# A change to a kernel

A Trainium2 kernel in raw Bass. Each change is traced through the code before it is run; then its result is given, and at the end why.

## The inputs

From the reference program:

~~~python
D_MODEL = 1024
BATCH = 1
SEQ = 512
DEPTH = 1
GRID_W = 64
MIX_WIDTH = D_MODEL
NA_HEADS = 8
NA_WIDTH = MIX_WIDTH // 2
NA_HEAD_DIM = NA_WIDTH // NA_HEADS
NA_WIN_ROWS = 8
NA_WIN_COLS = 16
HG_HEADS = 4
HG_WIDTH = MIX_WIDTH // 4
HG_VAL_DIM = HG_WIDTH // HG_HEADS
HG_KEY_DIM = 64
HG_KWIDTH = HG_HEADS * HG_KEY_DIM
HG_CHUNK = 64
MEM_TOKENS = 256
MEM_HEADS = 4
MEM_WIDTH = MIX_WIDTH // 4
MEM_HEAD_DIM = MEM_WIDTH // MEM_HEADS
IN_SPLITS = (NA_WIDTH, NA_WIDTH, NA_WIDTH,
             HG_KWIDTH, HG_KWIDTH, HG_KWIDTH,
             HG_WIDTH, HG_WIDTH,
             MEM_WIDTH)
IN_WIDTH = sum(IN_SPLITS)
PEER_HEADS = 8
PEER_NKEYS = 128
PEER_TOPK = 16
PEER_QDIM = 256
N_EXPERTS = PEER_NKEYS * PEER_NKEYS
PEER_BLOCK = 128
RMS_EPS = 1e-6
kernel_name = 'hybrid_natten_hgrn2_memxattn_peer_encoder'
_drawn_inputs = setup_inputs
def setup_inputs(seed: int = 0) -> dict:
    key = jax.random.key(seed)
    ks = jax.random.split(key, 16)
    nrm = lambda k, shape, scale: jax.random.normal(k, shape, jnp.float32) * scale
    return {
        'x': nrm(ks[0], (BATCH, SEQ, D_MODEL), 1.0),
        'mem': nrm(ks[1], (BATCH, MEM_TOKENS, D_MODEL), 1.0),
        'attn_norm_g': 1.0 + nrm(ks[2], (DEPTH, D_MODEL), 0.02),
        'w_in': nrm(ks[3], (DEPTH, D_MODEL, IN_WIDTH), D_MODEL ** -0.5),
        'na_rpb': nrm(ks[4], (DEPTH, NA_HEADS, 2 * NA_WIN_ROWS - 1, 2 * NA_WIN_COLS - 1), 0.1),
        'hg_lower_bound': nrm(ks[5], (2, DEPTH + 1, HG_KWIDTH), 0.1),
        'hg_out_norm_g': 1.0 + nrm(ks[6], (DEPTH, HG_WIDTH), 0.02),
        'mem_norm_g': 1.0 + nrm(ks[7], (DEPTH, D_MODEL), 0.02),
        'w_mem_kv': nrm(ks[8], (DEPTH, D_MODEL, 2 * MEM_WIDTH), D_MODEL ** -0.5),
        'w_out': nrm(ks[9], (DEPTH, MIX_WIDTH, D_MODEL), MIX_WIDTH ** -0.5),
        'ffn_norm_g': 1.0 + nrm(ks[10], (DEPTH, D_MODEL), 0.02),
        'peer_w_query': nrm(ks[11], (DEPTH, D_MODEL, PEER_HEADS * PEER_QDIM), D_MODEL ** -0.5),
        'peer_sub_keys': nrm(ks[12], (DEPTH, PEER_HEADS, 2, PEER_NKEYS, PEER_QDIM // 2), (PEER_QDIM // 2) ** -0.5),
        'peer_u': nrm(ks[13], (DEPTH, N_EXPERTS, D_MODEL), D_MODEL ** -0.5),
        'peer_v': nrm(ks[14], (DEPTH, N_EXPERTS, D_MODEL), 0.5),
        'final_norm_g': 1.0 + nrm(ks[15], (D_MODEL,), 0.02),
    }
def setup_inputs(seed=0):
    import zlib
    import numpy as np
    out = dict(_drawn_inputs(seed))
    spreads = {}
    factors = {'hg_out_norm_g': 13.135,
     'mem_norm_g': 5.814,
     'final_norm_g': 8.187,
     'na_rpb': 6.743,
     'ffn_norm_g': 3.519}
    for name, (base, spread) in spreads.items():
        noise = np.random.default_rng([zlib.crc32(name.encode()), seed]).standard_normal(out[name].shape)
        drawn = base * np.exp(spread * noise) if base else spread * noise
        out[name] = __import__('jax').numpy.asarray(drawn.astype(out[name].dtype))
    for name, factor in factors.items():
        out[name] = (out[name] * factor).astype(out[name].dtype)
    return out
~~~

## The kernel

This version passes the check below. Parts that the changes do not touch are left out, as marked.

~~~python
from contextlib import ExitStack
import numpy as np
import concourse.bass as bass
from concourse import mybir
F32 = mybir.dt.float32
F32R = mybir.dt.float32r
U32 = mybir.dt.uint32
ALU = mybir.AluOpType
ACT = mybir.ActivationFunctionType
AX = mybir.AxisListType
P = 128
T, D, MEM = 512, 1024, 256
NT, KD, MT = T // P, D // P, MEM // P
# ... lines 14 to 16 left out
NA_HEADS, MEM_HEADS, HG_HEADS, HD = 8, 4, 4, 64
WIN = 16
MAXK = 3 * P
RING_SLOTS = 4
# ... lines 21 to 26 left out
HPS = 2
# ... lines 28 to 31 left out
BANK = 512
# ... lines 33 to 46 left out
        self.sem, self.n = sem, 0
# ... lines 48 to 90 left out
def weight_order():
    order = []
    for job in mix_jobs():
        kind, a, b, _ = job
# ... lines 95 to 122 left out
def build_mix(nc, dram, keep, psum):
    jobs = mix_jobs()
    at = {job[:3]: n for n, job in enumerate(jobs)}
# ... lines 126 to 128 left out
    HALVES = 3
# ... lines 130 to 134 left out
    keep["spare"] = keep["joint"].enter_context(nc.sbuf_tensor("spare", [P, D], F32))
    with ExitStack() as ctx:
        def sb(name, shape, dt=F32):
            return ctx.enter_context(nc.sbuf_tensor(name, shape, dt))
        def sem(name):
            return ctx.enter_context(nc.semaphore(name))
        ident, hg_out = keep["ident"], keep["hg_out"]
        naq, nak, nav = keep["naq"], keep["nak"], keep["nav"]
        mq, mk, mv = keep["mq"], keep["mk"], keep["mv"]
# ... lines 144 to 238 left out
        def await_slot(eng, h):
            if h >= HALVES:
                p, second = divmod(h - HALVES, 2)
                if second:
                    eng.wait_ge(pe_done, at[z_jobs[p]] + 1)
                else:
                    eng.wait_ge(s_half, p + 1)
# ... lines 246 to 249 left out
        def _(sp):
# ... lines 251 to 254 left out
            for n, (kind, ct) in enumerate(weights):
# ... lines 256 to 262 left out
                if n == MASKS_AT:
                    sp.wait_ge(pe_done, at[("hT", KD - 1, 0)] + 1)
                    for g, of, start in mask_parts():
                        sp.dma_start(keep["spare"][:, start:start + of.stop - of.start],
                                     dram["window_masks"][:, g, of]).then_inc(s_mask, 16)
            bias = bias_table(keep)
# ... lines 269 to 283 left out
        def _(act):
# ... lines 285 to 292 left out
            act.activation(std[:, 0:NT], ss[:, 0:NT], ACT.Sqrt, bias=eps[:, 0:1], scale=1.0 / D).then_inc(s_std, 1)
            act.wait_ge(s_mem, 16 * MT)
# ... lines 295 to 297 left out
            act.wait_ge(s_sq, NT + MT + 1)
            act.activation(std[:, NT:], ss[:, NT:], ACT.Sqrt, bias=eps[:, 0:1], scale=1.0 / D).then_inc(s_std, 1)
# ... lines 300 to 302 left out
            def empty(key):
# ... lines 304 to 313 left out
                if kind == "iz":
                    if a:
                        act.wait_ge(pe_done, at[("iT", 0, 0)] + 1)
# ... lines 317 to 323 left out
                if kind in ("mq", "naq", "nak", "nav"):
                    if kind == "nav":
                        act.wait_ge(pe_done, at[("navT", a - 1, 0) if a else ("iT", 1, 0)] + 1)
# ... lines 327 to 371 left out
            for job in early_jobs:
                if job[0] == "hT":
                    k = job[1]
                    act.wait_ge(pe_done, at[job[:3]] + 1)
                    act.activation(h_hi[:, k, :], bank(at[job[:3]]), ACT.Identity, scale=gain_a[:, k:k + 1]).then_inc(s_hhi, 1)
# ... lines 377 to 405 left out
        def _(pool):
            pool.memset(arr[:, :, :, :, 0:1], 0.0).then_inc(s_scan, 1)
            def level_products(hp, lv):
                s = level_step(hp, lv)
                pool.wait_ge(s_exp, s + 1)
                if s >= RING:
                    pool.wait_ge(pe_done, at[("lev", (s - RING) % LEVELS, 2 * ((s - RING) // LEVELS) + 1)] + 1)
# ... lines 413 to 421 left out
            def far_queries(hp):
                pool.wait_ge(s_inter, 4 * (hp + 1))
                pool.wait_ge(s_ebt, 1)
                if hp:
                    pool.wait_ge(pe_done, at[("x", 1, NT - 1)] + 1)
# ... lines 427 to 459 left out
        def _(dve):
            dve.memset(eps[:], EPS).then_inc(s_rstd, 1)
            for part, rows in enumerate((range(NT), range(NT, NT + MT))):
                c = slice(rows[0], rows[-1] + 1)
                dve.wait_ge(s_std, part + 1)
                dve.reciprocal(rstd[:, c], std[:, c]).then_inc(s_rstd, 1)
                dve.wait_ge(s_rstd, part + 2)
# ... lines 467 to 475 left out
            def empty(key):
# ... lines 477 to 484 left out
                if kind == "mT":
                    dve.tensor_scalar(mT[:, a, :], src[:, 0:MEM], gain_m[:, a:a + 1], None, ALU.mult).then_inc(dve_ev, 1)
                if kind == "lev":
# ... lines 488 to 492 left out
                    if lv == 0:
                        if h >= 2:
                            dve.wait_ge(pe_done, at[("o", 0, 0)] + 1)
# ... lines 496 to 544 left out
            for job in jobs:
                split_next(rest_w, job)
                if job == next(j for j in jobs if j[0] == "e"):
                    dve.wait_ge(s_std, 3)
                    dve.tensor_scalar(lb1[:], lbt[:], 1.0, None, ALU.add).then_inc(s_lb, 1)
# ... lines 550 to 552 left out
                    dve.tensor_scalar(lb1[:], lb[:], -1.0, 1.0, ALU.mult, ALU.add).then_inc(s_lb, 1)
# ... lines 554 to 562 left out
                if job[:3] == ("iT", 1, 0):
                    await_emptied(dve, ("e", 1, 1))
                    dve.tensor_scalar(kk[:], kk[:], 1.0, None, ALU.add).then_inc(s_gate, 1)
# ... lines 566 to 569 left out
                    for d in range(2):
                        for hp in range(HPS):
                            dve.tensor_scalar(kk[:, d, hp, :], kk[:, d, hp, :], lb1[:, d, hp:hp + 1], lb[:, d, hp:hp + 1],
                                              ALU.mult, ALU.add).then_inc(s_gate, 1)
                    dve.wait_ge(s_gate, 6)
                    dve.wait_ge(s_lf, 1)
                    dve.tensor_scalar(kk[:], kk[:], -1.0, 1.0, ALU.mult, ALU.add).then_inc(s_k, 1)
                    dve.wait_ge(s_scan, 1)
                    for d in range(2):
                        for hp in range(HPS):
                            for n in range(NT):
                                seg = lf[:, d, hp, n * P:(n + 1) * P]
                                dve.tensor_tensor_scan(arr[:, d, hp, n, 1:P + 1], seg, seg, 0.0,
                                                       ALU.add, ALU.bypass).then_inc(s_scan, 1)
                    dve.wait_ge(s_k, 1)
                    dve.tensor_tensor(ksum[:], kk[:, 0, :, :], kk[:, 1, :, :], ALU.add).then_inc(s_ksum, 1)
# ... lines 586 to 594 left out
        def _(pe):
# ... lines 596 to 616 left out
            def run(n, key):
# ... lines 618 to 622 left out
                elif kind == "mT":
                    if a == 0:
                        pe.wait_ge(s_xn, NT + MT)
# ... lines 626 to 642 left out
                elif kind in ("navT", "iT"):
                    await_emptied(pe, ("nav" if kind == "navT" else "iz", a, 0))
# ... lines 645 to 675 left out
            def cross_pair(n, hp, m):
# ... lines 677 to 679 left out
                for t in others:
                    far = abs(t - m)
                    for side in range(2):
                        r = slice(HD * side, HD * side + HD)
# ... lines 684 to 695 left out
            first_z = at[("e", 0, 0)]
            for n, job in enumerate(jobs):
# ... lines 698 to 700 left out
                second = (job[0] == "lev" and job[2] % 2) or (job[0] == "x" and job[1] % 2)
                if second:
# ... lines 703 to 711 left out
                if job[:3] == ("mk", 0, 0):
# ... lines 713 to 715 left out
def build_attention(nc, dram, keep, psum):
    PAIRS_NA, PAIRS = NA_HEADS // 2, (NA_HEADS + MEM_HEADS) // 2
    STEPS = PAIRS * NT
    UNITS = 2 * STEPS
    S_SLOTS, T_SLOTS, T_LAG, V_LAG = 6, 4, 4, 3
    MID, EDGE = MAXK, 2 * P
# ... lines 722 to 727 stand in the diff
        def sem(name):
            return ctx.enter_context(nc.semaphore(name))
        ident, x_sb, hg_out = keep["ident"], keep["x"], keep["hg_out"]
        h2hi, h2lo = keep["h2hi"], keep["h2lo"]
        naq, nak, nav = keep["naq"], keep["nak"], keep["nav"]
# ... lines 733 to 739 stand in the diff
        nmax = small[:, 0, :]
# ... lines 741 to 747 stand in the diff
        eps = sb("eps2", [P, 1])
        warm = sb("warm", [P, 1])
        gain = sb("gain_f", [P, KD])
        s_x = sem("x_again")
        s_in, s_wo, s_u0 = sem("gain_in"), sem("wout_in"), sem("u_first_in")
        s_score, s_max, s_exp, s_inv, s_prob = (sem("score"), sem("nmax_ready"),
                                                          sem("exp_done"), sem("inv_ready"), sem("prob_ready"))
        s_turned, s_probT, s_pv, s_out, s_bm = (sem("turned"), sem("probT_ready"), sem("pv"), sem("mix_ready"),
                                                sem("bm_ready"))
# ... lines 757 to 769 stand in the diff
        def is_na(u):
            return unit(u)[0] < PAIRS_NA
        def width(u):
            return P * len(unit(u)[3])
        def rows(side):
            return slice(side * HD, side * HD + HD)
        def score_bank(u):
            return (0, 1, PROJ_BANK, PROJ_BANK + 1)[u % 4] if u < 2 * PAIRS else u % 2
        def score_user(u):
            return max((v for v in range(u) if score_bank(v) == score_bank(u)), default=None)
# ... lines 780 to 785 left out
        def _(sp):
# ... lines 787 to 789 left out
                    sp.dma_start(gain[:], dram["ffn_norm_g"]).then_inc(s_in, 16)
                    sp.dma_start(w_out[:], dram["w_out"].rearrange("(k p) n -> p k n", p=P)).then_inc(s_wo, 16)
            for n in range(USLOTS):
                sp.dma_start(keep["u_raw"][:, n, :, :], dram["peer_u"][n]).then_inc(s_u0, 16)
# ... lines 794 to 807 stand in the diff
            for kind in range(3):
                for h in range(2 if kind == 0 else 0, NA_HEADS):
                    masked_bias(pool, kind, h)
        def turned_h2(t, k):
            bank = TURN_BANK if t == NT - 1 and k >= 4 else H2_BANK
            return psum[:, bank, (k % 4) * P:(k % 4 + 1) * P]
        def h2_parts(eng, t, half):
            for k in range(4 * half, 4 * half + 4):
                src, c = turned_h2(t, k), slice(t * P, (t + 1) * P)
                if eng is nc.scalar:
                    if k % 4 == 0:
                        eng.wait_ge(s_hT, 2 * t + half + 1)
                    eng.activation(h2hi[:, k, c], src, ACT.Identity, scale=gain[:, k:k + 1]).then_inc(s_hi, 1)
                else:
                    if k % 4 == 0:
                        eng.wait_ge(s_hi, t * KD + 4 * (half + 1))
                    eng.scalar_tensor_tensor(h2lo[:, k, c], src, gain[:, k:k + 1], h2hi[:, k, c].bitcast(F32),
                                             ALU.mult, ALU.subtract).then_inc(s_lo, 1)
        def parts_at(eng, c):
            for half in range(2):
                t = tile_at(c, TURN_AT + 1 + half)
                if t is not None:
                    h2_parts(eng, t, half)
        @block.scalar
        def _(act):
            def exps(u):
                w = width(u)
                act.wait_ge(s_max, u + 1)
                dst = prob[:, u % S_SLOTS, 0:w]
                if is_na(u):
                    act.activation(dst, dst, ACT.Exp, bias=nmax[:, u:u + 1], scale=-1.0,
                                   accum_out=total[:, u:u + 1]).then_inc(s_exp, 1)
                else:
                    act.wait_ge(s_turned, u - S_SLOTS + 1)
                    act.activation(dst, psum[:, score_bank(u), 0:w], ACT.Exp, bias=nmax[:, u:u + 1],
# ... lines 843 to 849 left out
            for c in range(STEPS + TURN_AT + 3):
# ... lines 851 to 861 left out
                for n in splits_at(c):
                    if n == 2:
                        act.wait_ge(s_pv, STEPS)
                    act.copy(u_hi_of(n), u_raw[:, n, :, :]).then_inc(s_uhi, 1)
                parts_at(act, c)
                t = tile_at(c, ADD_AT)
                if t is not None:
                    if t == 0:
                        act.wait_ge(s_bm, 3 * NA_HEADS)
                    act.wait_ge(s_x2, 2 * (t + 1) + 1)
                    act.activation(h2[:, t % 2, :], x_sb[:, t, :], ACT.Square, accum_out=ss[:, t:t + 1]).then_inc(s_sq, 1)
                    act.wait_ge(s_sq, t + 1)
                    act.activation(std[:, t:t + 1], ss[:, t:t + 1], ACT.Sqrt, bias=eps[:, 0:1], scale=1.0 / D).then_inc(s_std, 1)
        @block.vector
        def _(dve):
# ... lines 877 to 879 left out
            def scaled_max(u):
                pair, side, g, keys = unit(u)
                w = width(u)
                dve.wait_ge(s_score, u + 1)
                if pair < PAIRS_NA:
                    h = 2 * pair + side
# ... lines 886 to 892 stand in the diff
                    dve.tensor_reduce(nmax[:, u:u + 1], psum[:, score_bank(u), 0:w], AX.X, ALU.max,
                                      negate=True).then_inc(s_max, 1)
            def invert(u):
                dve.wait_ge(s_exp, u + 1)
                dve.reciprocal(inv[:, u:u + 1], total[:, u:u + 1]).then_inc(s_inv, 1)
            def normalise(u):
                w = width(u)
                dve.wait_ge(s_inv, u + 1)
                dve.tensor_scalar(prob[:, u % S_SLOTS, 0:w], prob[:, u % S_SLOTS, 0:w], inv[:, u:u + 1], None,
                                  ALU.mult).then_inc(s_prob, 1)
            def move_out(c):
                g, pair = divmod(c, PAIRS)
                dve.wait_ge(s_pv, c + 1)
                dve.tensor_copy(mixT[:, pair, g * P:(g + 1) * P],
                                psum[:, VALUE_BANK, 0:P]).then_inc(s_out, 1)
            for c in range(STEPS + TURN_AT + 3):
# ... lines 909 to 917 left out
                if t is not None:
                    if t == 0:
                        dve.wait_ge(s_x, 16 * NT)
                    for half in range(2):
                        wide = slice(half * BANK, (half + 1) * BANK)
                        dve.wait_ge(s_proj, 2 * t + half + 1)
                        dve.tensor_tensor(x_sb[:, t, wide], psum[:, PROJ_BANK + half, :], x_sb[:, t, wide],
                                          ALU.add).then_inc(s_x2, 1)
                for n in splits_at(c):
                    dve.wait_ge(s_uhi, n + 1)
                    dve.tensor_tensor(u_lo_of(n), u_raw[:, n, :, :], u_hi_of(n).bitcast(F32), ALU.subtract).then_inc(s_ulo, 1)
                t = tile_at(c, SCALE_AT)
                if t is not None:
# ... lines 931 to 933 left out
                    dve.tensor_scalar(h2[:, t % 2, :], x_sb[:, t, :], rstd[:, t:t + 1], None, ALU.mult).then_inc(s_h2, 1)
                parts_at(dve, c)
        @block.tensor
        def _(pe):
            def scores(u):
                pair, side, g, keys = unit(u)
# ... lines 940 to 947 left out
                pe.matmul(psum[:, score_bank(u), 0:w], q, k, start=True, stop=True).then_inc(s_score, 1)
# ... lines 949 to 956 left out
            def values(c):
                pair, _, g, keys = unit(2 * c)
# ... lines 959 to 973 left out
            def project(t, piece):
# ... lines 975 to 980 left out
                for k in PIECES[piece]:
                    if k in (4, 5):
                        src = hg_out[:, k - 4, :]
                    else:
                        pair = k if k < 4 else k - 2
                        pe.wait_ge(s_out, PAIRS * t + pair + 1)
# ... lines 987 to 993 left out
            def activations(n):
                pe.wait_ge(s_ulo, n + 1)
                pe.wait_ge(s_x2, 2 * NT + n)
                pe.wait_ge(s_lo, KD * (GATHERED // P))
                for k in range(KD):
                    for i, (a, b) in enumerate(((u_hi_of(n), h2hi), (u_hi_of(n), h2lo), (u_lo_of(n), h2hi))):
                        last = pe.matmul(psum[:, PROJ_BANK + n, 0:GATHERED], a[:, k, :], b[:, k, 0:GATHERED],
                                         start=(k == 0 and i == 0), stop=(k == KD - 1 and i == 2))
                last.then_inc(s_act, 1)
            def turn_h2(t, half):
# ... lines 1004 to 1008 left out
                for k in range(4 * half, 4 * half + 4):
                    last = pe.transpose(turned_h2(t, k), h2[:, t % 2, k * P:(k + 1) * P], ident[:])
# ... lines 1011 to 1029 left out
                        turn_h2(t, half)
            activations(1)
    keep["joint"].close()
def build_routing(nc, dram, keep, psum):
# ... lines 1034 to 1040 stand in the diff
        def sem(name):
            return ctx.enter_context(nc.semaphore(name))
        ident, chosen, acts = keep["ident"], keep["chosen"], keep["acts"]
        h2hi, h2lo, iota = keep["h2hi"], keep["h2lo"], keep["iota"]
        u_raw, u_hi, u_lo, gel = keep["u_raw"], keep["u_hi"], keep["u_lo"], keep["gel"]
        u_hi2, u_lo2 = keep["u_hi2"], keep["u_lo2"]
# ... lines 1047 to 1050 left out
        query = sb("query", [P, 2, T])
# ... lines 1052 to 1058 left out
        HALVES = 4 * NT * TOPK
# ... lines 1060 to 1063 left out
        found = sb("found", [P, 3, NT, PH, TOPK])
        gsum = sb("gsum", [P, PH, NT])
        ginv = sb("ginv", [P, PH, NT])
        s_in = sem("keys_in")
# ... lines 1068 to 1074 stand in the diff
                                                    sem("pick_ready"), sem("picked"), sem("top_cast"))
        s_gin, s_gexp, s_g, s_turn, s_out = (sem("gate_in"), sem("gate_exp"), sem("gate_steps"), sem("chosen_pe"),
                                             sem("chosen_sb"))
        block = ctx.enter_context(nc.Block())
        def u_hi_of(n):
            return (u_hi, u_hi2)[n % 4 // 2][:, n % 2, :, :]
        def u_lo_of(n):
            return (u_lo, u_lo2)[n % 4 // 2][:, n % 2, :, :]
# ... lines 1083 to 1089 left out
        def _(sp):
# ... lines 1091 to 1096 left out
            for n in range(EARLY_ROUTING + 4):
                if query_at(n) is not None and query_at(n) + 2 < HC:
                    load_w(query_at(n) + 2)
                if USLOTS <= n < EARLY_ROUTING + USLOTS:
                    sp.wait_ge(s_ulo, n - USLOTS + 1)
                    sp.dma_start(u_raw[:, n % USLOTS, :, :], dram["peer_u"][n]).then_inc(s_u[n % USLOTS], 16)
                if n >= 4:
                    m = n - 4
                    sp.wait_ge(s_gel, m + 1)
# ... lines 1106 to 1111 left out
        def _(act):
# ... lines 1113 to 1117 left out
            def split_u(n):
                if n >= USLOTS:
                    act.wait_ge(s_u[n % USLOTS], 16 * (n // USLOTS))
                if n >= USLOTS:
                    act.wait_ge(s_act, n - USLOTS + 1)
                act.copy(u_hi_of(n), u_raw[:, n % USLOTS, :, :]).then_inc(s_uhi, 1)
            def gelu(m):
                act.wait_ge(s_act, m + 1)
                if m >= 2:
                    act.wait_ge(s_ast[m % 2], 16 * (m // 2))
                act.activation(gel[:, m % 2, 0:GATHERED], psum[:, 6 + m % 2, 0:GATHERED], ACT.Gelu).then_inc(s_gel, 1)
# ... lines 1129 to 1160 left out
        def key_numbers(eng, h):
            for c in range(2):
                dst = pick[:, h % 2, c, :, :].rearrange("p n (s a) -> p n s a", a=TOPK)
                eng.wait_ge(s_eq, 2 * h + c + 1)
                eng.wait_ge(s_cast, 2 * h + c + 1)
                eng.tensor_tensor(dst, dst, top_f[:, 2 * h + c, :, :].unsqueeze(2).to_broadcast([P, NT, TOPK, TOPK]),
                                  ALU.mult).then_inc(s_pick, 1)
        def rest_u(eng, n):
            if n >= USLOTS:
                eng.wait_ge(s_act, n - USLOTS + 1)
            eng.wait_ge(s_uhi, n + 1)
            eng.tensor_tensor(u_lo_of(n), u_raw[:, n % USLOTS, :, :], u_hi_of(n).bitcast(F32),
                              ALU.subtract).then_inc(s_ulo, 1)
        @block.gpsimd
        def _(pool):
# ... lines 1176 to 1192 left out
        def _(dve):
# ... lines 1194 to 1214 left out
            def reduce_picks(h):
                dve.wait_ge(s_pick, 2 * (h + 1))
                for c in range(2):
                    dve.tensor_reduce(found[:, c, :, h, :], pick[:, h % 2, c, :, :].rearrange("p n (s a) -> p n s a", a=TOPK),
                                      AX.X, ALU.add).then_inc(s_red, 1)
            for n in range(HC):
# ... lines 1221 to 1224 left out
                dve.tensor_reduce(top_f[:, n, :, :], top_i[:, n, :, :].unsqueeze(3), AX.X, ALU.add).then_inc(s_cast, 1)
# ... lines 1226 to 1254 left out
            dve.tensor_reduce(gsum[:], best[:], AX.X, ALU.add).then_inc(s_g, 1)
# ... lines 1256 to 1261 left out
        def _(pe):
            for n in range(PREDONE, EARLY_ROUTING):
                pe.wait_ge(s_ulo, n + 1)
                if n >= 2:
                    pe.wait_ge(s_gel, n - 1)
                for k in range(KD):
                    for i, (a, b) in enumerate(((u_hi_of(n), h2hi), (u_hi_of(n), h2lo), (u_lo_of(n), h2hi))):
                        last = pe.matmul(psum[:, 6 + n % 2, 0:GATHERED], a[:, k, :], b[:, k, 0:GATHERED],
                                         start=(k == 0 and i == 0), stop=(k == KD - 1 and i == 2))
                last.then_inc(s_act, 1)
# ... lines 1272 to 1292 left out
            for j in range(3):
                if j == 2:
                    pe.wait_ge(s_g, 3)
                for t in range(NT):
# ... lines 1297 to 1302 stand in the diff
    TURNS = TILES // USLOTS
    CHUNKS = DENSE // CHUNK
    QUADS = CHUNK // FOUR
    SPAN = 12
# ... lines 1307 to 1309 left out
    assert USLOTS == 4 and QUADS == SPAN // 3 * 4 and CHUNKS * SPAN + PIECES < TILES
    with ExitStack() as ctx:
        def sb(name, shape, dt=F32):
            return ctx.enter_context(nc.sbuf_tensor(name, shape, dt))
        def sem(name):
            return ctx.enter_context(nc.semaphore(name))
        chosen, gates, acts, h2hi, h2lo = keep["chosen"], keep["gates"], keep["acts"], keep["h2hi"], keep["h2lo"]
        iota, u_raw, u_hi, u_lo, gel = keep["iota"], keep["u_raw"], keep["u_hi"], keep["u_lo"], keep["gel"]
        u_hi2, u_lo2 = keep["u_hi2"], keep["u_lo2"]
        keep["picked"] = nc.dram_tensor("picked", [P, 3, GATHERED], F32).ap()
        keep["later"] = ExitStack()
        keep["u_again"] = [keep["later"].enter_context(nc.semaphore(f"u_again_in{i}")) for i in range(USLOTS)]
# ... lines 1322 to 1327 left out
        s_uhi, s_ulo, s_act, s_gel = sem("u4_hi_r"), sem("u4_lo_r"), sem("act4_pe"), sem("gel4_r")
        s_ast = [sem("acts4_out0"), sem("acts4_out1")]
        s_picked = sem("picked_out")
        block = ctx.enter_context(nc.Block())
        def u_hi_of(s):
            return (u_hi, u_hi2)[s // 2][:, s % 2, :, :]
        def u_lo_of(s):
            return (u_lo, u_lo2)[s // 2][:, s % 2, :, :]
        def quads_of(i):
            first = i // 3 * 4 + i % 3
            return (first, first + 1) if i % 3 == 2 else (first,)
        def wait(eng, s, value):
            if not (isinstance(value, int) and value <= 0):
                eng.wait_ge(s, value)
        @block.sync
        def _(sp):
            def load(turn, e):
                m = turn * USLOTS + e
                wait(sp, s_ulo, m - USLOTS - AHEAD + 1)
                sp.dma_start(u_raw[:, e, :, :], dram["peer_u"][bass.ds(EARLY_ROUTING + m, 1), :, :, :]
                             .rearrange("a p k j -> p (a k) j")).then_inc(s_u[e], 16)
            def store(turn, e):
                m = turn * USLOTS + e
                sp.wait_ge(s_gel, m + 1)
# ... lines 1352 to 1361 left out
            for e in range(USLOTS):
                sp.wait_ge(s_ulo, TILES - USLOTS - AHEAD + e + 1)
# ... lines 1364 to 1373 left out
        def _(dve):
# ... lines 1375 to 1385 left out
            def rest_u(tile, e):
                m = tile + AHEAD
                s = (e + AHEAD) % USLOTS
                wait(dve, s_act, m - USLOTS + 1)
                dve.wait_ge(s_uhi, m - AHEAD + 1)
                dve.tensor_tensor(u_lo_of(s), u_raw[:, s, :, :], u_hi_of(s).bitcast(F32), ALU.subtract).then_inc(s_ulo, 1)
# ... lines 1392 to 1403 left out
            for e in range(2):
                dve.wait_ge(s_uhi, TILES - AHEAD + e + 1)
                dve.tensor_tensor(u_lo_of(e), u_raw[:, e, :, :], u_hi_of(e).bitcast(F32), ALU.subtract).then_inc(s_ulo, 1)
        @block.tensor
        def _(pe):
            def activations(m, s):
                wait(pe, s_ulo, m - AHEAD + 1)
                wait(pe, s_gel, m - 1)
# ... lines 1412 to 1415 left out
                last.then_inc(s_act, 1)
# ... lines 1417 to 1436 left out
        def _(act):
            def split_ahead(turn, e):
                s, m = (e + AHEAD) % USLOTS, turn * USLOTS + e + AHEAD
                wait(act, s_u[s], (turn + (e + AHEAD) // USLOTS) * 16)
                wait(act, s_act, m - USLOTS + 1)
                act.copy(u_hi_of(s), u_raw[:, s, :, :]).then_inc(s_uhi, 1)
            def gelu(turn, e):
                m = turn * USLOTS + e
                act.wait_ge(s_act, m + 1)
                wait(act, s_ast[e % 2], (turn * (USLOTS // 2) + e // 2) * 16)
                act.activation(gel[:, e % 2, 0:GATHERED], psum[:, 6 + e % 2, 0:GATHERED], ACT.Gelu).then_inc(s_gel, 1)
# ... lines 1448 to 1461 left out
            for m in range(TILES):
# ... lines 1463 to 1467 left out
                if turn == TURNS - 1 and e in (1, 2):
                    act.wait_ge(keep["u_again"][e - 1], 16)
                    act.copy(u_hi_of(e - 1), u_raw[:, e - 1, :, :]).then_inc(s_uhi, 1)
                if 1 <= c <= CHUNKS and i < PIECES:
                    store(c - 1, i)
# ... lines 1473 to 1478 stand in the diff
    COLS = 32
    QUADS = GATHERED // 4
    PER = 2
    VG = 4 * PER
    SPOTS = 2 * (DENSE // P)
    ACTS, SUMS = SPOTS, SPOTS + 2
    CLOSE = QUADS // PER // 2
    CH = DENSE // CHUNK
    ORDER = (0, 2, 3, 1)
    assert PER * ROUNDS == QUADS and SUMS + 2 <= BANKS and E == 4
    with ExitStack() as ctx:
        def sb(name, shape, dt=F32):
            return ctx.enter_context(nc.sbuf_tensor(name, shape, dt))
        def sem(name):
            return ctx.enter_context(nc.semaphore(name))
        x_sb, gates, acts, iota = keep["x"], keep["gates"], keep["acts"], keep["iota"]
        h2hi, h2lo, u_raw, u_hi, u_lo, gel = keep["h2hi"], keep["h2lo"], keep["u_raw"], keep["u_hi"], keep["u_lo"], keep["gel"]
        v_raw = sb("v_raw", [P, E, D])
        v_hi = sb("v_hi", [P, 2, D], F32R)
        v_lo = sb("v_lo", [P, 2, D], F32R)
# ... lines 1499 to 1505 left out
        row_i = sb("row_i", [P, GATHERED], U32)
        spot_i = sb("spot_i", [P, GATHERED], U32)
        spot = sb("spot", [P, GATHERED])
        coef = sb("coef", [P, 4, P // 4 * COLS])
# ... lines 1510 to 1516 stand in the diff
        s_u = [sem(f"u5_in{i}") for i in range(E)]
        s_v = [sem(f"v_in{i}") for i in range(E)]
        s_g = [sem(f"g_in{i}") for i in range(2)]
        s_rows = [sem(f"rows_in{z}") for z in range(PER + 1)]
        last_rows = u_raw[:].rearrange("p s k j -> p s (k j)")
        s_uhi, s_ulo, s_act, s_gel = sem("u5_hi_r"), sem("u5_lo_r"), sem("act5_pe"), sem("gel5_r")
# ... lines 1523 to 1529 left out
        block = ctx.enter_context(nc.Block())
        def wait(eng, s, value):
            if not (isinstance(value, int) and value <= 0):
                eng.wait_ge(s, value)
        def over_rounds(eng, body):
            body(0, "first")
            body(1, "open")
            with eng.Fori(2, CLOSE) as it:
                body(it, "plain")
            body(CLOSE, "close")
            body(CLOSE + 1, "open")
            with eng.Fori(CLOSE + 2, ROUNDS - 1) as it:
# ... lines 1542 to 1551 left out
        def _(sp):
# ... lines 1553 to 1558 left out
            def loads(it, kind):
                for e in range(E):
                    if inside(kind, e, 4):
                        n, s, _ = tile_of(it, e, 4)
                        wait(sp, s_ulo, it * E + e - 1)
                        sp.dma_start(u_raw[:, s, :, :], dram["peer_u"][bass.ds(n, 1), :, :, :]
                                     .rearrange("a p k j -> p (a k) j")).then_inc(s_u[s], 16)
                    if inside(kind, e, 3):
                        n, s, _ = tile_of(it, e, 3)
                        load_v(n, s)
                    if e % 2 == 0 and inside(kind, e, 2):
                        n, s, _ = tile_of(it, e, 2)
# ... lines 1571 to 1577 left out
            sp.dma_start(fgain[:], dram["final_norm_g"].to_broadcast([P, D])).then_inc(s_fg, 16)
# ... lines 1579 to 1585 left out
        def _(pool):
# ... lines 1587 to 1597 left out
            def gather_rows(r):
                if r == ROUNDS - 1:
                    pool.wait_ge(s_ulo, NKEYS - 2)
# ... lines 1601 to 1618 left out
        def _(act):
            def split_u(n, s, turn):
# ... lines 1621 to 1624 left out
                wait(act, s_act, n - 1)
                act.copy(u_hi[:, s % 2, :, :], u_raw[:, s, :, :]).then_inc(s_uhi, 1)
# ... lines 1627 to 1630 left out
            def gelu(n, s):
                act.wait_ge(s_act, n + 1)
                wait(act, s_wgt, n - 1)
                act.activation(gel[:, s % 2, 0:DENSE], psum[:, ACTS + s % 2, 0:DENSE], ACT.Gelu).then_inc(s_gel, 1)
# ... lines 1635 to 1651 left out
            for i, t in enumerate(ORDER):
                act.wait_ge(s_acc, 2 * i + 2)
                act.activation(junk[:], x_sb[:, t, :], ACT.Square, accum_out=ss[:, i:i + 1]).then_inc(s_sq, 1)
# ... lines 1655 to 1657 left out
                act.activation(std[:, i:i + 1], ss[:, i:i + 1], ACT.Sqrt, bias=eps[:, 0:1], scale=1.0 / D).then_inc(s_std, 1)
        @block.vector
        def _(dve):
            def rest_u(n, s):
                wait(dve, s_act, n - 1)
                dve.wait_ge(s_uhi, n - 1)
                dve.tensor_tensor(u_lo[:, s % 2, :, :], u_raw[:, s, :, :], u_hi[:, s % 2, :, :].bitcast(F32),
                                  ALU.subtract).then_inc(s_ulo, 1)
# ... lines 1666 to 1668 left out
            def weigh(n, s, turn):
                dve.wait_ge(s_gel, n + 1)
# ... lines 1671 to 1678 left out
            def accumulate(i, half, bank):
                dst = x_sb[:, i, half * BANK:(half + 1) * BANK]
                dve.tensor_tensor(dst, psum[:, bank, :], dst, ALU.add).then_inc(s_acc, 1)
# ... lines 1682 to 1688 left out
            def weights_of(it, z, half):
# ... lines 1690 to 1692 left out
                at = ((it - 1 - half * CLOSE) * PER + z) * (COLS - 1) + COLS - 1
                dve.tensor_copy(window[:, z, :, :], coef[:, :, bass.ds(at, COLS)]).then_inc(s_window, 1)
            def body(it, kind):
                for e in range(E):
                    if inside(kind, e, 2):
                        n, s, _ = tile_of(it, e, 2)
# ... lines 1699 to 1716 left out
            dve.scalar_tensor_tensor(flat[:, 0, :], picked[:, 0, :], float(NKEYS), picked[:, 1, :], ALU.mult, ALU.add).then_inc(s_flat, 1)
            dve.wait_ge(s_flat, 1)
            dve.tensor_copy(row_i[:], flat[:, 0, :]).then_inc(s_index, 1)
            for c in range(2):
                half = slice(c * P, (c + 1) * P)
                dve.scalar_tensor_tensor(flat[:, 1, half], flat[:, 0, half], float(GATHERED), iota[:], ALU.mult, ALU.add).then_inc(s_flat, 1)
            dve.wait_ge(s_flat, 3)
            dve.tensor_copy(spot_i[:, 0:P], flat[:, 1, 0:P]).then_inc(s_index, 1)
            dve.tensor_scalar(spot_i[:, P:2 * P], flat[:, 1, P:2 * P], float(P), None, ALU.add).then_inc(s_index, 1)
# ... lines 1726 to 1750 left out
        def _(pe):
            def activations(n, s):
                wait(pe, s_ulo, n - 1)
                wait(pe, s_gel, n - 1)
# ... lines 1755 to 1758 left out
                last.then_inc(s_act, 1)
# ... lines 1760 to 1782 left out
            def body(it, kind):
                for e in range(E):
                    if inside(kind, e, 1):
                        n, s, _ = tile_of(it, e, 1)
                        activations(n, s)
                    outputs(it * E + e, e, kind, e)
                    if kind != "first" and e % 2:
# ... lines 1790 to 1794 left out
    keep["later"].close()
# ... lines 1796 to 1814 left out
def _pairwise_rpb(rpb):
    pad = np.pad(rpb, ((0, 0), (0, 0), (WIN, WIN))).transpose(0, 2, 1)
    return np.stack([pad[:, :, ROWS - 1 - r:2 * ROWS - 1 - r] for r in range(ROWS)]).reshape(ROWS, NA_HEADS, -1)
def _tiles(w):
    return w.reshape(KD, P, -1, P).transpose(2, 1, 0, 3)
def _columns(g):
    return g.reshape(-1, P).T
def build(nc, dram):
    gates = nc.dram_tensor("gates", [T // CHUNK, NKEYS, NKEYS, CHUNK], F32).ap()
    acts = nc.dram_tensor("acts", [EARLY, NKEYS, T], F32).ap()
    with ExitStack() as ctx:
        def sb(where, name, shape, dt=F32, side=None):
            return where.enter_context(nc.sbuf_tensor(name, shape, dt, side=side))
# ... lines 1828 to 1847 stand in the diff
            keep["h2lo"] = sb(ctx, "h2lo", [P, KD, T], F32R, side="right")
# ... lines 1849 to 1854 stand in the diff
            build_routing(nc, dram, keep, psum)
            build_gates(nc, dram, keep, psum)
        build_experts(nc, dram, keep, psum)
def kernel(x, mem, attn_norm_g, w_in, na_rpb, hg_lower_bound, hg_out_norm_g, mem_norm_g, w_mem_kv, w_out,
# ... lines 1859 to 1862 left out
    for s in range(2):
        head_mean[s * HD:(s + 1) * HD, s * HD:(s + 1) * HD] = 1.0 / HD
    a = np.asarray
    arrays = {
# ... lines 1867 to 1870 left out
        "hg_lower_bound": a(hg_lower_bound).reshape(2, 2, HPS, P).transpose(3, 0, 2, 1),
# ... lines 1872 to 1874 left out
        "peer_v": a(peer_v)[0].reshape(NKEYS, NKEYS, D), "final_norm_g": a(final_norm_g).reshape(1, D),
# ... lines 1876 to 1881 left out
    dram = {k[3:]: nc.dram_tensor(k, v.shape, F32, kind="ExternalInput").ap() for k, v in arrays.items()}
    dram["out"] = nc.dram_tensor("out", (T, D), F32, kind="ExternalOutput").ap()
    build(nc, dram)
    r = run_bass_kernel_spmd(nc, [arrays], core_ids=[0])
    return r.results[0]["out"].reshape(1, T, D)
~~~

## The check

Each version is built for the chip and then run in the instruction-level simulator with its race detector on. The run must end, and the outputs must be finite and agree with the reference within bounds. A version can fail by a data race, a semaphore race, a deadlock, NaN or inf, wrong values, a read of memory that it has not written, or a refusal by the build. The simulator fills memory that was never written with NaN and refuses most reads of bytes that still belong to an earlier tile.

## Change 1, to the kernel above

~~~diff
--- before.py
+++ after.py
@@ -722,6 +722,13 @@
     TURN_BANK, VALUE_BANK, H2_BANK, PROJ_BANK = 2, 4, 5, 6
     PIECES = ((4, 5), (0, 1), (2, 3), (6, 7))
     ADD_AT, SCALE_AT, TURN_AT = 4, 5, 5
+    kept = RING_SLOTS * KD * P + HPS * T + 8 * T + NT * NA_HEADS * HD + 2 * T + 2 * MEM + MT * MEM_HEADS * HD + D
+    first = nc.sbuf_base - 4 * kept + 4 * P
+    pair = 2 * KD * P * 4
+    second = first + 2 * pair + 4 * (2 * T + 3 * T)
+    early = [nc.alloc_sbuf_tensor_at(name, [P, 2, KD, P], F32R, offset=at)
+             for name, at in (("u_hi_early", first), ("u_hi2_early", second), ("u_lo_early", first + pair),
+                              ("u_lo2_early", second + pair))]
     with ExitStack() as ctx:
         def sb(name, shape, dt=F32):
             return ctx.enter_context(nc.sbuf_tensor(name, shape, dt))
@@ -733,7 +740,7 @@
         mq, mk, mv = keep["mq"], keep["mk"], keep["mv"]
         mixT = sb("mixT", [P, PAIRS, T])
         bias = bias_table(keep)
-        bm = sb("bias_masked", [P, NA_HEADS, MID + 2 * EDGE])
+        bm = [sb(f"bias_masked{kind}", [P, NA_HEADS, wide]) for kind, wide in enumerate((EDGE, MID, EDGE))]
         prob = sb("prob", [P, S_SLOTS, MAXK])
         probT = sb("probT", [P, T_SLOTS, MAXK])
         small = keep["ring"][:, NA_HEADS * MAXK:NA_HEADS * MAXK + 3 * UNITS].rearrange("p (n u) -> p n u", n=3)
@@ -741,7 +748,7 @@
         total = small[:, 1, :]
         inv = small[:, 2, :]
         w_out = sb("w_out", [P, KD, D])
-        h2 = keep["ring"][:, 0:2 * D].rearrange("p (n d) -> p n d", n=2)
+        h2 = bm[0][:].rearrange("p (n h) k -> p n (h k)", n=2)
         ss = sb("ss2", [P, NT])
         std = sb("std2", [P, NT])
         rstd = sb("rstd2", [P, NT])
@@ -757,13 +764,15 @@
         s_proj, s_x2, s_sq, s_std, s_rstd, s_h2 = (sem("proj"), sem("x2"), sem("sumsq2"), sem("std2_r"),
                                                    sem("rstd2_r"), sem("h2_ready"))
         s_hT, s_hi, s_lo = sem("h2T_pe"), sem("h2hi_r"), sem("h2lo_r")
-        s_uhi, s_ulo, s_act = keep["u3_hi_r"], keep["u3_lo_r"], keep["act3_pe"]
+        keep["u_first"] = ExitStack()
+        s_uhi, s_ulo, s_act = (keep["u_first"].enter_context(nc.semaphore(n)) for n in ("u3_hi_r", "u3_lo_r", "act3_pe"))
+        keep["u3"] = s_uhi, s_ulo, s_act
         u_raw = keep["u_raw"]
         block = ctx.enter_context(nc.Block())
         def u_hi_of(n):
-            return (keep["u_hi"], keep["u_hi2"])[n // 2][:, n % 2, :, :]
+            return early[n // 2][:, n % 2, :, :]
         def u_lo_of(n):
-            return (keep["u_lo"], keep["u_lo2"])[n // 2][:, n % 2, :, :]
+            return early[2 + n // 2][:, n % 2, :, :]
         def unit(u):
             g, pair, side = u // (2 * PAIRS), (u // 2) % PAIRS, u % 2
             return pair, side, g, (key_tiles(g) if pair < PAIRS_NA else [0, 1])
@@ -794,14 +803,13 @@
             sp.wait_ge(s_u0, 16 * USLOTS)
         PARTS = sorted(mask_parts(), key=lambda part: part[0])
         def masked_of(h, g):
-            _, of, start = next(part for part in PARTS if part[0] == (g if g in (0, NT - 1) else 1))
-            return bm[:, h, start:start + of.stop - of.start], of
+            return bm[(0, 1, 1, 2)[g]][:, h, :]
         def masked_count(h, g):
             return (0, 1, 1, 2)[g] * NA_HEADS + h + 1
         def masked_bias(eng, kind, h):
             _, of, start = PARTS[kind]
             wide = slice(start, start + of.stop - of.start)
-            eng.tensor_tensor(bm[:, h, wide], keep["spare"][:, wide], bias[:, h, of], ALU.add).then_inc(s_bm, 1)
+            eng.tensor_tensor(bm[kind][:, h, :], keep["spare"][:, wide], bias[:, h, of], ALU.add).then_inc(s_bm, 1)
         @block.gpsimd
         def _(pool):
             pool.wait_ge(s_bm, 2)
@@ -886,7 +894,7 @@
                     if u >= S_SLOTS:
                         dve.wait_ge(s_turned, u - S_SLOTS + 1)
                     dve.wait_ge(s_bm, masked_count(h, g))
-                    dve.tensor_tensor_reduce(prob[:, u % S_SLOTS, 0:w], psum[:, score_bank(u), 0:w], masked_of(h, g)[0],
+                    dve.tensor_tensor_reduce(prob[:, u % S_SLOTS, 0:w], psum[:, score_bank(u), 0:w], masked_of(h, g),
                                              scale=-1.0, scalar=-NEG, op0=ALU.add, op1=ALU.min,
                                              accum_out=nmax[:, u:u + 1]).then_inc(s_max, 1)
                 else:
@@ -1034,7 +1042,10 @@
     HC = 2 * PH
     WSLOTS, SSLOTS = 3, 4
     FIRST_QUERY = 1
+    keep["carry"] = ExitStack()
     keep["acts"] = nc.dram_tensor("acts_first", [NKEYS, NKEYS, GATHERED], F32).ap()
+    keep["u_hi2"] = keep["carry"].enter_context(nc.sbuf_tensor("u_hi2", [P, 2, KD, P], F32R))
+    keep["u_lo2"] = keep["carry"].enter_context(nc.sbuf_tensor("u_lo2", [P, 2, KD, P], F32R))
     with ExitStack() as ctx:
         def sb(name, shape, dt=F32):
             return ctx.enter_context(nc.sbuf_tensor(name, shape, dt))
@@ -1068,7 +1079,7 @@
         s_w = [sem(f"wq_in{i}") for i in range(WSLOTS)]
         s_whi, s_wlo = sem("wq_hi_r"), sem("wq_lo_r")
         s_u = [sem(f"u3_in{i}") for i in range(USLOTS)]
-        s_uhi, s_ulo, s_act, s_gel = keep["u3_hi_r"], keep["u3_lo_r"], keep["act3_pe"], sem("gel3_r")
+        s_uhi, s_ulo, s_act, s_gel = *keep["u3"], sem("gel3_r")
         s_ast = [sem("acts3_out0"), sem("acts3_out1")]
         s_q, s_qsb, s_s, s_ssb = sem("query_pe"), sem("query_sb"), sem("scores_pe"), sem("scores_sb")
         s_top, s_ab, s_eq, s_pick, s_red, s_cast = (sem("top_steps"), sem("ab_ready"), sem("eq_ready"),
@@ -1297,6 +1308,7 @@
                     last = pe.transpose(psum[:, CHOSEN_BANKS[j], t * P:(t + 1) * P],
                                         found[:, j, t, :, :].rearrange("p h s -> p (h s)"), ident[:])
                 last.then_inc(s_turn, 1)
+    keep["u_first"].close()
 def build_gates(nc, dram, keep, psum):
     FOUR = 4
     TILES = NKEYS - EARLY_ROUTING
@@ -1473,6 +1485,7 @@
                 if c < CHUNKS:
                     for q in quads_of(i):
                         move(c, q)
+    keep["carry"].close()
 def build_experts(nc, dram, keep, psum):
     E = USLOTS
     ROUNDS = NKEYS // E
@@ -1510,7 +1523,7 @@
         window = sb("window", [P, PER, 4, COLS])
         rows = sb("rows", [P, VG, D])
         fgain = sb("fgain", [P, D])
-        junk = nc.alloc_sbuf_tensor_at("junk", [P, D], F32, offset=keep["spare_at"])
+        junk = sb("junk", [P, D])
         ss = sb("ss4", [P, NT])
         std = sb("std4", [P, NT])
         rstd = sb("rstd4", [P, NT])
@@ -1828,20 +1841,15 @@
         psum = ctx.enter_context(nc.psum_tensor("psum", [P, BANKS, BANK], F32))
         keep = {"gates": gates, "acts": acts, "ident": sb(ctx, "ident", [P, P])}
         keep["gates_out"] = [ctx.enter_context(nc.semaphore(f"gates_out{i}")) for i in range(2)]
-        start = nc.sbuf_base
-        for name, shape in (("naq", [P, 4, T]), ("nak", [P, 4, T]), ("nav", [P, NT, NA_HEADS * HD]), ("mq", [P, 2, T]),
-                            ("mk", [P, 2, MEM]), ("mv", [P, MT, MEM_HEADS * HD])):
-            keep[name] = sb(ctx, name, shape)
-        room = 2 * KD * P * 4
-        assert nc.sbuf_base == start + 4 * room
-        for n, name in enumerate(("u_hi", "u_lo", "u_hi2", "u_lo2")):
-            keep[name] = nc.alloc_sbuf_tensor_at(name, [P, 2, KD, P], F32R, offset=start + n * room)
-        keep["spare_at"] = start + 2 * room
-        for name in ("u3_hi_r", "u3_lo_r", "act3_pe"):
-            keep[name] = ctx.enter_context(nc.semaphore(name))
         with ExitStack() as mixing:
             keep["ring"] = sb(mixing, "wring", [P, RING_SLOTS * KD * P])
             keep["hg_out"] = sb(mixing, "hg_out", [P, HPS, T])
+            keep["naq"] = sb(mixing, "naq", [P, 4, T])
+            keep["nak"] = sb(mixing, "nak", [P, 4, T])
+            keep["nav"] = sb(mixing, "nav", [P, NT, NA_HEADS * HD])
+            keep["mq"] = sb(mixing, "mq", [P, 2, T])
+            keep["mk"] = sb(mixing, "mk", [P, 2, MEM])
+            keep["mv"] = sb(mixing, "mv", [P, MT, MEM_HEADS * HD])
             build_mix(nc, dram, keep, psum)
             keep["x"] = sb(ctx, "x_sb", [P, NT, D], side="right")
             keep["h2hi"] = sb(ctx, "h2hi", [P, KD, T], F32R, side="right")
@@ -1849,6 +1857,8 @@
             keep["u_raw"] = sb(ctx, "u_raw", [P, USLOTS, KD, P], side="right")
             build_attention(nc, dram, keep, psum)
         keep["iota"] = sb(ctx, "iota", [P, P])
+        keep["u_hi"] = sb(ctx, "u_hi", [P, 2, KD, P], F32R)
+        keep["u_lo"] = sb(ctx, "u_lo", [P, 2, KD, P], F32R)
         keep["gel"] = sb(ctx, "gel", [P, 2, T])
         with ExitStack() as routed:
             keep["chosen"] = sb(routed, "chosen", [P, 3, T])
~~~

### Trace

**Step 1, the hunks in order.**
- Attention head: `kept`, `first`, `pair`, `second`, and four F32R tensors in `early` placed by address.
- `bm` becomes three tiles, widths EDGE, MID, EDGE.
- `h2` moves from `ring[:, 0:2*D]` to `bm[0]`.
- `u3_hi_r`, `u3_lo_r`, `act3_pe` are taken in `keep["u_first"]`; `u_hi_of` and `u_lo_of` point into `early`.
- `masked_of` and `masked_bias` index `bm[kind]`; `tensor_tensor_reduce` takes the view without `[0]`.
- Routing: `keep["carry"]` holds `u_hi2`, `u_lo2`; semaphores come from `keep["u3"]`; `u_first` closes at the end.
- Gates: `carry` closes. Experts: `junk` is an ordinary tile.
- Build: `naq` to `mv` move behind `ring` and `hg_out` inside `mixing`; `u_hi`, `u_lo` are allocated after `iota`.

**Step 2, where `first` lies.** Let R be the start of `ring`, in bytes per partition. `ring` is 4·8·128·4 = 16384, so 0..16384. `hg_out` 2·512·4 gives 16384..20480. `naq` 20480..28672, `nak` 28672..36864, `nav` 36864..45056, `mq` ..49152, `mk` ..51200, `mv` ..53248, `spare` ..57344. `kept` = 4096+1024+4096+2048+1024+512+512+1024 = 14336 floats = 57344 bytes. With `spare` the only left-side tile of `joint`, `first` = R+512. Lines 126 to 134 could hold another tile of `joint`; they are left out. The sum names exactly the printed tiles.

**Step 3, do the routing names find the same bytes?** After `mixing` closes, `iota` takes R..R+512, `u_hi` 512..8704, `u_lo` 8704..16896. `first` = 512 and `first + pair` = 8704 with `pair` = 8192. `gel` is 2·512·4 = 4096, to 20992; `chosen` 3·512·4 = 6144, to 27136. `second` = 512 + 16384 + 4·2560 = 27136, where `carry` puts `u_hi2`; `u_lo2` follows at 35328 = `second + pair`. All four agree, so tiles split in attention are read in routing under the new names. `iota`, `gel`, `chosen` touch none of them, and the remaining routing tiles start at 43520.

**Step 4, what `early` overlays in attention.** `u_hi_of(0)` covers 512..4608 and `u_hi_of(1)` 4608..8704, both on the bias table. `u_lo_of(0)` covers 8704..12800, `u_lo_of(1)` 12800..16896. `u_hi_of(2)`, `(3)` cover 27136..35328, on `naq` and `nak`. `u_lo_of(2)`, `(3)` cover 35328..43520, on `nak` and `nav`.

**Step 5, the bias table.** Can ACT overwrite bias that Pool or DVE still reads? ACT waits `s_bm` for `3 * NA_HEADS` = 24 before tile 0's Square, at an early trip of its queue. All 24 masked sums are then done. The u splits must follow the last NA scores in the passing layout too, since `u_hi` lay on `naq`, which places them in the last group or later; the ACT wait precedes them. DVE's `u_lo` write waits `s_uhi`, which carries the order on.

**Step 6, tiles 2 and 3 over `naq`, `nak`, `nav`.** Before n = 2, ACT has `act.wait_ge(s_pv, STEPS)`, 24. Every value product is complete, and each follows its scores. `s_uhi` passes this to DVE. Closed for both high and low parts.

**Step 7, `hg_out`.** `u_lo_of(1)` reaches 16896, the first 512 bytes of `hg_out`, being `hg_out[:, 0, 0:128]`. Those are columns of token tile 0, read by `project(0, ...)` only. That product ends before `s_x2` reaches 3, and DVE itself waited on `s_proj` for tile 0 long before. Harmless.

**Step 8, `small`.** It starts at float 3072, byte 12288. UNITS = 48, so `nmax` is 12288..12480, `total` ..12672, `inv` ..12864. `u_lo_of(0)` overwrites `nmax`, `total` and `inv[0:32]`; `u_lo_of(1)` the rest. Does any unit still need them? `exps(47)` reads `nmax[47]`, `invert(47)` reads `total[47]`, `normalise(47)` reads `inv[47]`. DVE runs `invert(47)` behind `s_exp` 48, so a split placed after it in DVE's queue is ordered against ACT. The trip of the split comes from `splits_at`, in lines 780 to 785, left out. The loop runs to c = 31, while the last units are scored at c = 23, and n = 2 must come after value product 23. A split at c of 25 or later is clean; one at 23 or earlier would spoil the last statistics. The printed lines do not decide it.

**Step 9, `h2` on `bm[0]`.** 8·256 = 2048 floats, viewed as [P, 2, 1024]. Is `bm[0]` still read when h2 is first written? Only g = 0 reads it. ACT's Square for tile 0 waits `s_x2` for 3: both projection halves of tile 0, which need `s_out` for all six pairs of g = 0, hence their exps, hence their maxima. Every read of `bm[0]` precedes it. The writes precede it by `s_bm` 24. Later reuse of the two slots runs under the same semaphores as before.

**Step 10, mask shapes.** PARTS is sorted by group, so kinds 0, 1, 2 have widths 256, 384, 256; the mapping `(0, 1, 1, 2)[g]` matches, and `w` equals the tile width for each group. The count in `masked_count` keeps its order. The operand types are unchanged.

**Step 11, semaphores.** `u_first` stays open past attention's `ctx`, with lower-taken semaphores released beneath it. `s_uhi`, `s_ulo`, `s_act` keep their values into routing, where the splits count on from n = 4, as `pe.wait_ge(s_ulo, n + 1)` expects. A free-list allocator handles this; the Trainium skill does not say how names are handed out. Gates takes its own `u4_*` names.

**Step 12, lifetimes and space.** `carry` is opened after `chosen` and before routing's `ctx`; it closes after gates' `ctx`, in stack order. Experts uses only `u_hi`, `u_lo`. `junk` adds 4096 while `u_hi2`, `u_lo2` give back 16384. Attention, mix and routing totals do not grow. No `spare_at` reader is left in the printed lines.

**Step 13, weighing.** Addresses, names and widths agree to the byte. The riskiest new access is DVE's `u_lo_of(0)` over `nmax`, `total` and `inv`; it closes if the splits follow `dve.wait_ge(s_exp, u + 1)` of unit 47, which the late window makes likely. Next are the out-of-order release of `u_first` and an unseen tile in `joint`. The forecast is a pass, with a race or wrong values as the alternative.

Verdict before the run: it passes the check (chance of passing: 73 in 100).

### Result

The version read memory that it had not written, or went out of bounds.

~~~text
RuntimeError: Attempt to read data for sbuf tensor u_hi2 (id: 72) accessed memory that's potentially conflicting with
  - u_hi2_early_2102 (line 729, 
~~~

## Trying a fix

The message names `u_hi2` (id 72) as the tensor being read and `u_hi2_early_2102`, created at line 729, as the conflicting one; the rest is cut. Step 3 matched both addresses at 27136 and took that as enough. In attention, `u_hi_of(2)` writes through `early[1]`; routing makes `keep["u_hi2"]` a second tensor there and, likely with `PREDONE` 2, `pe` first reads tile 2 through it, before anything was written under that name. The bytes still belong to `u_hi2_early`. The new routing assignments set this off. `u_lo2` has the same slip against `early[3]`. The repair must carry the written tensors into routing and gates while `carry` keeps their space reserved. Tiles 4 and 5 are written anew through `u_hi` and `u_lo`, so those names can stay.

~~~diff
--- before.py
+++ after.py
@@ -768,4 +768,5 @@
         s_uhi, s_ulo, s_act = (keep["u_first"].enter_context(nc.semaphore(n)) for n in ("u3_hi_r", "u3_lo_r", "act3_pe"))
         keep["u3"] = s_uhi, s_ulo, s_act
+        keep["u_hi2"], keep["u_lo2"] = early[1], early[3]
         u_raw = keep["u_raw"]
         block = ctx.enter_context(nc.Block())
@@ -1045,6 +1046,6 @@
     keep["carry"] = ExitStack()
     keep["acts"] = nc.dram_tensor("acts_first", [NKEYS, NKEYS, GATHERED], F32).ap()
-    keep["u_hi2"] = keep["carry"].enter_context(nc.sbuf_tensor("u_hi2", [P, 2, KD, P], F32R))
-    keep["u_lo2"] = keep["carry"].enter_context(nc.sbuf_tensor("u_lo2", [P, 2, KD, P], F32R))
+    keep["carry"].enter_context(nc.sbuf_tensor("u_hi2", [P, 2, KD, P], F32R))
+    keep["carry"].enter_context(nc.sbuf_tensor("u_lo2", [P, 2, KD, P], F32R))
     with ExitStack() as ctx:
         def sb(name, shape, dt=F32):
~~~

Routing and gates now read and rewrite tiles 2 and 3 of each turn through the tensors attention wrote, so the ownership conflict goes away. The unused `u_hi2` and `u_lo2` reservations keep 27136 to 43520 free of other tiles, and no space total changes. The remaining risks are a carried read of `u_hi` in a left-out line, a left-out allocation that shifts the reservation, and a later fault hidden by this stop. A pass is likely. Chance of passing: 82 in 100.

The patched version passed the check.

The run confirms that one handle per tile from attention into routing and gates satisfies the check; it was not run on a chip. The patch changes no address and no order of the work, so it only quiets the check; it adds no wait and gives up no part of the change. That `PREDONE` is 2 was a guess, marked as likely. The `u_lo2` half was not tested alone. Nothing in the printed lines asserts that the two reservations start at `second`; a check there would catch a shifted allocation.

## Why change 1 failed

The simulator goes by the tensor under which bytes were last written, and refuses most reads through another one. The rule comes from the stated check and the message. Before the change, attention and routing both took the slots from `keep["u_hi2"]` and `keep["u_lo2"]`, which `build` had allocated once, so writer and reader had the same handle. A chip has addresses and no owners.

On a chip. Only the checker objects to this; by the code and the pages no harm to the result on a chip follows (not run).

The trace in hindsight. Step 3 reached the place, "so tiles split in attention are read in routing under the new names", and closed it because the addresses agree. It assumed that equal bytes suffice, although the check "refuses most reads of bytes that still belong to an earlier tile".

Step 13 then wrote that "Addresses, names and widths agree to the byte", which is false of the names: one slot is `u_hi2_early` in attention and `u_hi2` in routing. It called `u_lo_of(0)` over `nmax` the riskiest access and passed over this one. The address sums of steps 2 to 4 recount correctly. Step 8's doubt about the splits and step 13's about `u_first` are not borne out: the patched version keeps both arrangements and passes.

To carry over. When a change splits one tensor into two allocations at the same address across phases, list for each slot the name of its last writer and first reader. Equal addresses do not satisfy this simulator for most reads if data crosses under a new name.
